# A change to a kernel

A Trainium2 kernel in raw Bass. Each change is traced through the code before it is run; then its result is given, and at the end why.

## The inputs

From the reference program:

~~~python
D_MODEL = 1024
BATCH = 1
SEQ = 128
DEPTH = 2
DEC_BATCH = 1
DEC_SEQ = 512
PAST_LEN = 256
GRID_W = 64
HEAD_DIM = 64
RET_HEADS = 4
RWKV_HEADS = 8
MLSTM_HEADS = 4
RET_W = RET_HEADS * HEAD_DIM
RWKV_W = RWKV_HEADS * HEAD_DIM
MLSTM_W = MLSTM_HEADS * HEAD_DIM
MIX_W = RET_W + RWKV_W + MLSTM_W
RWKV_DECAY_RANK = 64
RWKV_A_RANK = 64
RWKV_GATE_RANK = 128
MLSTM_GATES = 2 * 2 * MLSTM_HEADS
RET_IN = 4 * RET_W
RWKV_IN = 3 * RWKV_W + RWKV_DECAY_RANK + RWKV_A_RANK + RWKV_GATE_RANK
MLSTM_IN = 4 * MLSTM_W + MLSTM_GATES
IN_COLS = RET_IN + RWKV_IN + MLSTM_IN
CHUNK = 128
ROPE_BASE = 10000.0
PEER_HEADS = 8
PEER_NKEYS = 128
PEER_EXPERTS = PEER_NKEYS * PEER_NKEYS
PEER_QDIM = 256
PEER_HALF = PEER_QDIM // 2
PEER_TOPK = 16
PEER_BLOCK = 128
DEEPNORM_ALPHA = (2 * DEPTH) ** 0.25
DEEPNORM_BETA = (8 * DEPTH) ** -0.25
LN_EPS = 1e-5
kernel_name = 'hybrid_ret_rwkv7_mlstm_peer_dit_step'
~~~

The reference program's inputs, by name, type and shape:

~~~text
x_prompt: float32 [1, 128, 1024]
x_sample: float32 [1, 512, 1024]
c: float32 [1, 1024]
state_ret: float32 [1, 2, 2, 4, 64, 64]
state_rwkv: float32 [1, 2, 2, 8, 64, 64]
state_mlstm_c: float32 [1, 2, 2, 4, 64, 64]
state_mlstm_n: float32 [1, 2, 2, 4, 64]
state_mlstm_m: float32 [1, 2, 2, 4]
c_ctx: float32 [1024]
w_mod: float32 [2, 1024, 6144]
b_mod: float32 [2, 6144]
w_in: float32 [2, 1024, 3856]
w_out: float32 [2, 1024, 1024]
ret_decay: float32 [2, 2, 4]
ret_gn: float32 [2, 2, 256]
rwkv_mu: float32 [2, 1792]
rwkv_w0: float32 [2, 2, 512]
rwkv_w_up: float32 [2, 2, 64, 512]
rwkv_a0: float32 [2, 2, 512]
rwkv_a_up: float32 [2, 2, 64, 512]
rwkv_g_up: float32 [2, 128, 512]
rwkv_kk: float32 [2, 512]
rwkv_ka: float32 [2, 512]
rwkv_rk: float32 [2, 512]
rwkv_gn: float32 [2, 2, 512]
mlstm_conv: float32 [2, 3, 512]
mlstm_gate_bias: float32 [2, 2, 2, 4]
mlstm_gn: float32 [2, 2, 256]
ln1: float32 [2, 2, 1024]
ln2: float32 [2, 2, 1024]
peer_wq: float32 [2, 1024, 2048]
peer_keys: float32 [2, 8, 2, 128, 128]
peer_u: float32 [2, 16384, 1024]
peer_v: float32 [2, 16384, 1024]
~~~

## The kernel

This version passes the check below. Parts that the changes do not touch are left out, as marked.

~~~python
from contextlib import ExitStack
import concourse.bass as bass
from concourse import mybir
P = 128
D_MODEL = 1024
KC = D_MODEL // P
NT = 5
TOK = NT * P
LAT = TOK - P
DEPTH = 2
HD = 64
CT_RW = 14
CT = CT_RW + 4
COLS = 1 + P + 1 + LAT + 1
IN = COLS - 2
TM = 1552
ML_V, ML_O, GATES = 1024, 1280, 1536
TOPK = 16
NB = 64
NBATCH = TOK // NB
GRP = 4
NGRP = P // GRP
NPRM = 46
EPS = 1e-5
# ... lines 25 to 30 stand in the diff
ds = bass.ds
def tile(nc, ctx, name, shape, dt=F32):
    return ctx.enter_context(nc.sbuf_tensor(f"{name}_{nc.next_id()}", shape, dt))
class Chain:
    def __init__(self, eng, sem):
        self.eng, self.sem, self.n = eng, sem, 0
    def inc(self, ins):
        self.n += 1
        ins.then_inc(self.sem, 1)
    def sync(self):
        self.eng.wait_ge(self.sem, self.n)
    def __call__(self, ins):
        self.inc(ins)
        self.sync()
class Phase:
    def __init__(self, nc, sems):
        self.nc, self.names, self.ctx = nc, sems.split(), ExitStack()
    def __enter__(self):
        self.s = {n: self.ctx.enter_context(self.nc.semaphore(f"{n}_{self.nc.next_id()}")) for n in self.names}
        return self
    def __exit__(self, *a):
        self.ctx.close()
    def sem(self, n):
        return self.s[n]
    def sb(self, name, shape, dt=F32):
        return tile(self.nc, self.ctx, name, shape, dt)
    def meet(self):
        nums = [h.num for h in self.s.values()]
        self.nc.gpsimd.sem_clear(range(min(nums), max(nums) + 1))
        self.nc.all_engine_barrier()
# ... lines 61 to 65 left out
def of_layer(ap, layer):
    names = " ".join("abcdefg"[:len(ap.shape) - 1])
    rest = names.split()
    return ap[ds(layer, 1)].rearrange(f"l {names} -> (l {rest[0]}) {' '.join(rest[1:])}")
def tile_cols(t):
    return 1 if isinstance(t, int) else t * P + 2
def load_all(nc, loads):
    with Phase(nc, "loaded") as ph:
        with nc.Block() as block:
            @block.sync
            def _(sp):
                for dst, src in loads:
                    sp.dma_start(dst, src).then_inc(ph.sem("loaded"), 16)
                sp.wait_ge(ph.sem("loaded"), 16 * len(loads))
        ph.meet()
def build(nc, D):
    with ExitStack() as ctx:
        def sb(name, shape, dt=F32):
            return tile(nc, ctx, name, shape, dt)
        PS = ctx.enter_context(nc.psum_tensor("PS", [P, 8, 512], F32))
        ident = sb("ident", [P, P])
        ones = sb("ones", [P, P])
        modT = sb("modT", [P, NT, 32])
        grow = sb("grow", [2, 2, D_MODEL])
        selc = sb("selc", [2, 2, P])
        X = D["x_work"]
        load_all(nc, [(ident[:], D["c_ident"]), (ones[:], D["c_ones"]), (selc[:], D["c_selc"]), (X, D["x"])])
        with nc.Fori(0, DEPTH) as layer:
            modulation(nc, D, layer, modT, grow, PS, ident)
            with ExitStack() as mixer:
                def mb(name, shape, dt=F32):
                    return tile(nc, mixer, name, shape, dt)
                B = {"chan": mb("chan", [P, CT, COLS]),
                     "tokm": mb("tokm", [P, NT, TM]),
                     "prm": mb("prm", [P, NPRM])}
                with nc.sbuf_tensor("hT", [P, KC, TOK], F32) as hT:
                    normalise(nc, X, hT, modT, 0, PS, ident)
                    project_in(nc, D, layer, hT, B, PS)
                B["kkn"] = mb("kkn", [P, 4, IN])
                B["gates"] = mb("gates", [P, NT, 16])
                prepare(nc, D, layer, B, PS)
                B["Y"] = mb("Y", [P, NT, D_MODEL])
# ... lines 108 to 119 stand in the diff
    with Phase(nc, "cond_loaded bias_loaded w0_loaded w1_loaded w2_loaded silu_ready w_used rows_ready cols_ready mod_ready") as ph:
        S = ph.sem
        cond = ph.sb("cond", [P, KC, 2])
        scond = ph.sb("scond", [P, KC, 2])
        bmod = ph.sb("bmod", [2, 6 * D_MODEL])
        mrow = ph.sb("mrow", [2, 6 * D_MODEL])
        wm = ph.sb("wm", [P, NW, HALF])
        with nc.Block() as block:
            @block.sync
            def _(sp):
                sp.dma_start(cond[:], D["cond"]).then_inc(S("cond_loaded"), 16)
                sp.dma_start(bmod[:], of_layer(D["b_mod"], layer)).then_inc(S("bias_loaded"), 16)
                for i in range(16):
                    hf, kc = divmod(i, 8)
                    if i >= NW:
                        sp.wait_ge(S("w_used"), i - NW + 1)
                    sp.dma_start(wm[:, i % NW, :], of_layer(D["w_mod"], layer)[kc * P:(kc + 1) * P, hf * HALF:(hf + 1) * HALF]).then_inc(S(f"w{i % NW}_loaded"), 16)
            @block.scalar
            def _(act):
                act.wait_ge(S("cond_loaded"), 16)
                act.activation(scond[:], cond[:], ACT.Silu).then_inc(S("silu_ready"), 1)
            @block.tensor
            def _(pe):
                pe.wait_ge(S("silu_ready"), 1)
                for i in range(16):
                    hf, kc = divmod(i, 8)
                    pe.wait_ge(S(f"w{i % NW}_loaded"), 16 * (i // NW + 1))
# ... lines 147 to 153 left out
                for k, sec in enumerate((0, 1, 3, 4)):
                    for c in range(KC):
                        j = k * KC + c
                        mm = pe.transpose(PS[:, 6, 2 * j:2 * j + 2],
                                          mrow[:, (sec * KC + c) * P:(sec * KC + c + 1) * P], ident[0:2, 0:2])
                mm.then_inc(S("cols_ready"), 1)
            @block.vector
            def _(dve):
                dve.wait_ge(S("bias_loaded"), 16)
                for hf in range(2):
                    dve.wait_ge(S("w_used"), 8 * hf + 8)
                    dve.tensor_tensor(mrow[:, hf * HALF:(hf + 1) * HALF], PS[0:2, 0:6, :].rearrange("p b n -> p (b n)"),
                                      bmod[:, hf * HALF:(hf + 1) * HALF], ALU.add).then_inc(S("rows_ready"), 1)
                dve.wait_ge(S("rows_ready"), 2)
                dve.tensor_copy(grow[:, 0, :], mrow[:, 2 * D_MODEL:3 * D_MODEL]).then_inc(S("mod_ready"), 1)
                dve.tensor_copy(grow[:, 1, :], mrow[:, 5 * D_MODEL:6 * D_MODEL]).then_inc(S("mod_ready"), 1)
                dve.wait_ge(S("cols_ready"), 1)
                cols = PS[:, 6, 0:64].rearrange("p (j c) -> p c j", c=2)
                dve.tensor_copy(modT[:, 0, :], cols[:, 0, :]).then_inc(S("mod_ready"), 1)
                dve.tensor_copy(modT[:, 1:NT, :], bc(cols[:, 1, :], 1, NT - 1)).then_inc(S("mod_ready"), 1)
                dve.wait_ge(S("mod_ready"), 4)
                for c in (8, 24):
                    dve.tensor_scalar(modT[:, :, c:c + 8], modT[:, :, c:c + 8], 1.0, None, ALU.add).then_inc(S("mod_ready"), 1)
                dve.wait_ge(S("mod_ready"), 6)
        ph.meet()
def normalise(nc, X, hT, modT, first, PS, ident):
    with Phase(nc, "x_loaded var_ready root_ready norm_ready turned dve_step done") as ph:
        S = ph.sem
        x = ph.sb("nx", [P, D_MODEL])
        xn = ph.sb("nxn", [P, D_MODEL])
        st = ph.sb("nst", [P, 2, 6])
        mv = ph.sb("nmv", [P, 4])
        with nc.Fori(0, NT) as t:
            with nc.Block() as block:
                @block.sync
                def _(sp):
                    sp.dma_start(x[:], of_layer(X, t)).then_inc(S("x_loaded"), 16)
                @block.vector
                def _(dve):
# ... lines 193 to 198 left out
                    dve.tensor_scalar(mv[:, 2:3], mv[:, 1:2], EPS, None, ALU.add).then_inc(S("var_ready"), 1)
                    dve.wait_ge(S("root_ready"), 1)
                    ch(dve.reciprocal(mv[:, 3:4], mv[:, 2:3]))
                    dve.tensor_scalar(xn[:], x[:], mv[:, 0:1], mv[:, 3:4], ALU.subtract, ALU.mult).then_inc(S("norm_ready"), 1)
                @block.scalar
                def _(act):
                    act.wait_ge(S("var_ready"), 1)
                    act.activation(mv[:, 2:3], mv[:, 2:3], ACT.Sqrt).then_inc(S("root_ready"), 1)
                    act.wait_ge(S("turned"), 1)
                    m = modT[:, ds(t, 1), :].rearrange("p a j -> p (a j)")
                    for k in range(KC):
                        act.activation(hT[:, k, ds(t * P, P)], PS[:, k // 4, (k % 4) * P:(k % 4 + 1) * P], ACT.Identity,
                                       scale=m[:, first + 8 + k:first + 9 + k], bias=m[:, first + k:first + k + 1]).then_inc(S("done"), 1)
                    act.wait_ge(S("done"), KC)
                @block.tensor
                def _(pe):
                    pe.wait_ge(S("norm_ready"), 1)
                    for k in range(KC):
                        mm = pe.transpose(PS[:, k // 4, (k % 4) * P:(k % 4 + 1) * P], xn[:, k * P:(k + 1) * P], ident[:])
                    mm.then_inc(S("turned"), 1)
            ph.meet()
def project_in(nc, D, layer, hT, B, PS):
    chan, tokm, prm = B["chan"], B["tokm"], B["prm"]
    with Phase(nc, "prm_loaded pads_zero wa_loaded wb_loaded acc_ready acc_read ta_loaded tb_loaded tacc_ready tacc_read") as ph:
        S = ph.sem
        wt = ph.sb("wt", [P, 2, KC, P])
# ... lines 225 to 228 left out
        with nc.Block() as block:
            @block.sync
            def _(sp):
                sp.dma_start(prm[:], of_layer(D["prm"], layer)).then_inc(S("prm_loaded"), 16)
                sp.wait_ge(S("prm_loaded"), 16)
                with sp.Fori(0, CT // 2) as i:
                    for b in range(2):
                        sp.wait_ge(S("acc_ready"), i * 2 + b + 1)
                        sp.dma_start(wt[:, b], of_layer(of_layer(D["w_ch"], layer), i * 2 + b)).then_inc(S(WL[b]), 16)
                w_tm = of_layer(D["w_tm"], layer)
                for i, w in enumerate(widths):
                    if i >= 2:
                        sp.wait_ge(S("tacc_ready"), NT * (i - 1))
                    sp.dma_start(wk[:, i % 2, :, 0:w], w_tm[:, :, i * 512:i * 512 + w]).then_inc(S(TL[i % 2]), 16)
            @block.gpsimd
            def _(pool):
                for c in (0, 1 + P, COLS - 1):
                    pool.memset(chan[:, :, c:c + 1], 0.0).then_inc(S("pads_zero"), 1)
                pool.wait_ge(S("pads_zero"), 3)
            @block.tensor
            def _(pe):
                pe.sem_inc(S("acc_ready"), 2)
# ... lines 251 to 270 left out
            def _(act):
                act.sem_inc(S("acc_read"), 4)
                with act.Fori(0, CT // 2) as i:
                    for b in range(2):
                        act.wait_ge(S("acc_ready"), i * 2 + b + 3)
                        act.activation(chan[:, ds(i * 2 + b, 1), P + 2:P + 2 + LAT].rearrange("p a n -> p (a n)"),
                                       PS[:, 2 * b, :], ACT.Copy).then_inc(S("acc_read"), 1)
                        act.activation(chan[:, ds(i * 2 + b, 1), 1:P + 1].rearrange("p a n -> p (a n)"),
                                       PS[:, 2 * b + 1, 0:P], ACT.Copy).then_inc(S("acc_read"), 1)
                act.wait_ge(S("acc_read"), 4 + 2 * CT)
            @block.vector
            def _(dve):
                n = 0
                for i, w in enumerate(widths):
                    for t in range(NT):
                        dve.wait_ge(S("tacc_ready"), n + 1)
                        dve.tensor_copy(tokm[:, t, i * 512:i * 512 + w], PS[:, 4 + n % 4, 0:w]).then_inc(S("tacc_read"), 1)
                        n += 1
                dve.wait_ge(S("tacc_read"), n)
        ph.meet()
def prepare(nc, D, layer, B, PS):
    chan, tokm, prm, kkn, gates = B["chan"], B["tokm"], B["prm"], B["kkn"], B["gates"]
    with Phase(nc, "c_loaded shifted conv_ready silu_done low_done key_ready square_ready sums_ready root_ready z_ready ln_ready dve_step act_step") as ph:
        S = ph.sem
# ... lines 295 to 307 left out
        with nc.Block() as block:
            @block.sync
            def _(sp):
                for dst, src in loads:
                    sp.dma_start(dst, src).then_inc(S("c_loaded"), 16)
            @block.vector
            def _(dve):
# ... lines 315 to 318 left out
                dve.tensor_tensor(rw[:, :, 1:IN + 1], rw[:, :, 1:IN + 1], tmp[:], ALU.add).then_inc(S("shifted"), 1)
# ... lines 320 to 326 left out
                dve.tensor_tensor(t0, t0, t1, ALU.add).then_inc(S("conv_ready"), 1)
                dve.wait_ge(S("c_loaded"), 16 * len(loads))
                dve.tensor_tensor(gates[:], tokm[:, :, GATES:TM], bc(gbias[:], 1, NT), ALU.add).then_inc(S("z_ready"), 1)
# ... lines 330 to 376 left out
            def _(pe):
                pe.wait_ge(S("square_ready"), 1)
                pe.wait_ge(S("c_loaded"), 16 * len(loads))
                for i in range(8):
                    a = (0, 321)[i % 2]
                    n = (321, IN - 321)[i % 2]
                    pe.matmul(PS[:, i, 0:n], blk[:], t2[:, i // 2, a:a + n], start=True, stop=True).then_inc(S("sums_ready"), 1)
        ph.meet()
def rwkv(nc, D, layer, B, PS, ident, ones):
    with ExitStack() as ctx:
        def sb(name, shape, dt=F32):
            return tile(nc, ctx, name, shape, dt)
# ... lines 389 to 402 left out
        with Phase(nc, "zeroed") as ph:
            with nc.Block() as block:
                @block.gpsimd
                def _(pool):
                    pool.memset(W["state"][:], 0.0).then_inc(ph.sem("zeroed"), 1)
                    pool.memset(B["Y"][:], 0.0).then_inc(ph.sem("zeroed"), 1)
                    pool.wait_ge(ph.sem("zeroed"), 2)
# ... lines 410 to 415 left out
def rwkv_tiles(nc, B, W, PS, ident, ones, tiles):
# ... lines 417 to 427 left out
    with Phase(nc, "cur_ready z_ready a_ready vt_turned sg_ready rate_ready vt_ready cum_ready exp_ready feat_ready "
                   "tok_turned tok_ready g_ready g_read l_ready inv_start pow_ready pow_dve pow_act merge_ready merge_act merge_dve "
                   "lm_ready rh_ready rhn_ready sa_ready sas_ready y_ready chunk_done dve_step") as ph:
        S = ph.sem
        with nc.Block() as block:
            @block.scalar
            def _(act):
                for d in range(2):
# ... lines 436 to 438 left out
                    act.activation(low[:], chan[:, 12, ds(c0, P)], ACT.Copy).then_inc(S("cur_ready"), 1)
                    act.activation(v[:], chan[:, 8:12, ds(c0, P)], ACT.Copy).then_inc(S("cur_ready"), 1)
# ... lines 441 to 447 left out
                    act.activation(vt[:], PS[:, 2, :], ACT.Copy).then_inc(S("vt_ready"), 1)
# ... lines 449 to 455 left out
                    act.activation(btk[:], PS[:, 6, :], ACT.Copy).then_inc(S("tok_ready"), 1)
                    act.activation(ktk[:], PS[:, 7, :], ACT.Copy).then_inc(S("tok_ready"), 1)
                    for k in range(3):
                        act.wait_ge(S("pow_ready"), 4 * d + k + 1)
                        act.activation(E[:], bank2(0), ACT.Copy).then_inc(S("pow_act"), 1)
                        act.activation(ET[:], bank2(2), ACT.Copy).then_inc(S("pow_act"), 1)
                    for k in range(3):
                        act.wait_ge(S("merge_ready"), 6 * d + 2 * k + 1)
                        act.activation(E[:], bank2(0), ACT.Copy).then_inc(S("merge_act"), 1)
                    act.wait_ge(S("rh_ready"), d + 1)
                    act.activation(by_parity(RH[:], HD), halves(0), ACT.Copy, scale=-1.0).then_inc(S("rhn_ready"), 1)
                    act.wait_ge(S("sa_ready"), d + 1)
                    act.activation(SA[:], PS[:, 2, :], ACT.Copy).then_inc(S("sas_ready"), 1)
            @block.vector
            def _(dve):
                ch = Chain(dve, S("dve_step"))
                for d in range(2):
# ... lines 473 to 483 left out
                    last = P - 1 if d == 0 else 0
# ... lines 485 to 631 left out
        def sb(name, shape, dt=F32):
            return tile(nc, ctx, name, shape, dt)
# ... lines 634 to 648 left out
                def _(pool):
                    pool.memset(W["state"][:], 0.0).then_inc(S("zeroed"), 1)
                    pool.memset(W["m"][:], 0.0).then_inc(S("zeroed"), 1)
                    pool.memset(W["va"][:], 1.0).then_inc(S("zeroed"), 1)
                    pool.wait_ge(S("zeroed"), 3)
                @block.scalar
                def _(act):
                    act.activation(W["rdec"][:], W["rdec"][:], ACT.Exp).then_inc(S("lg_ready"), 1)
                    act.wait_ge(S("dist_ready"), 1)
                    act.activation(W["wret"][:], W["wret"][:], ACT.Exp).then_inc(S("w_ready"), 1)
                    act.activation(W["fret"][:], W["fret"][:], ACT.Exp).then_inc(S("w_ready"), 1)
                    act.wait_ge(S("w_ready"), 2)
# ... lines 661 to 678 left out
def linear_tiles(nc, B, W, PS, ident, ones, tiles):
# ... lines 680 to 688 left out
    with Phase(nc, "cur_ready v_ready qk_turned qk_ready b_ready diag_ready cb_ready logs_ready w_ready s_ready sc_ready "
                   "sct_turned sct_ready o_ready u_ready chunk_done dve_step") as ph:
        S = ph.sem
        with nc.Block() as block:
            @block.gpsimd
            def _(pool):
                for d in range(2):
                    if d:
                        pool.wait_ge(S("chunk_done"), d)
                    for i, c0 in enumerate((512, ML_V)):
                        pool.tensor_copy(va[:, 4 * i:4 * i + 4, 0:HD], tokm[:, ds(tiles[d], 1), c0:c0 + 256].rearrange("p a (h n) -> p (a h) n", h=4)).then_inc(S("v_ready"), 1)
            @block.scalar
            def _(act):
                for d in range(2):
# ... lines 703 to 707 left out
                    act.activation(qT[:, 2:4, :], chan[:, 14:16, ds(c0, P)], ACT.Copy).then_inc(S("cur_ready"), 1)
                    act.activation(kT[:, 2:4, :], chan[:, 16:18, ds(c0, P)], ACT.Copy).then_inc(S("cur_ready"), 1)
                    act.wait_ge(S("qk_turned"), d + 1)
                    act.activation(qT[:, 0:2, :], heads(4, P)[:, 0:2, :], ACT.Copy).then_inc(S("qk_ready"), 1)
                    act.activation(kT[:, 0:2, :], heads(4, P)[:, 2:4, :], ACT.Copy).then_inc(S("qk_ready"), 1)
                    act.wait_ge(S("logs_ready"), d + 1)
                    act.activation(Dm[:], Dm[:], ACT.Exp).then_inc(S("w_ready"), 1)
                    act.activation(sm[:], sm[:], ACT.Exp).then_inc(S("w_ready"), 1)
                    act.wait_ge(S("sct_turned"), d + 1)
                    act.activation(SCT[:], PS[:, 4:6, :].rearrange("p b (h n) -> p (b h) n", n=P), ACT.Copy).then_inc(S("sct_ready"), 1)
            @block.vector
            def _(dve):
                ch = Chain(dve, S("dve_step"))
                for d in range(2):
# ... lines 722 to 724 left out
                    dve.tensor_tensor(diag[:], bc(ident[:], 1, 4), bc(c[:], 2, P), ALU.mult).then_inc(S("diag_ready"), 1)
# ... lines 726 to 738 left out
                    dve.wait_ge(S("w_ready"), 2 * d + 2)
# ... lines 740 to 751 left out
                    dve.wait_ge(S("o_ready"), d + 1)
# ... lines 753 to 773 left out
            def _(pe):
                for d in range(2):
# ... lines 776 to 802 left out
                    mm.then_inc(S("o_ready"), 1)
# ... lines 804 to 810 left out
def post_norm_dve(dve, S, ch, t, x, st, mv, lnr):
# ... lines 812 to 815 left out
    dve.tensor_scalar(mv[:, 2:3], mv[:, 1:2], EPS, None, ALU.add).then_inc(S("var_ready"), 1)
# ... lines 817 to 820 left out
    dve.tensor_tensor(t[:], t[:], lnr[:, 1, :], ALU.add).then_inc(S("row_ready"), 1)
def mix_out(nc, D, layer, B, X, grow, selc, PS, ident):
    with ExitStack() as ctx:
        def sb(name, shape, dt=F32):
            return tile(nc, ctx, name, shape, dt)
# ... lines 826 to 835 left out
def mix_tile(nc, B, W, X, grow, selc, PS, ident, t, cond):
# ... lines 837 to 839 left out
    with Phase(nc, "x_loaded stored cur_ready rk_ready heads_ready gate_ready gb_ready gbs_ready hvar_ready hroot_ready mix_ready "
                   "turned T_ready out_ready var_ready root_ready row_ready dve_step") as ph:
        S = ph.sem
        with nc.Block() as block:
            @block.sync
            def _(sp):
                sp.dma_start(x[:], of_layer(X, t)).then_inc(S("x_loaded"), 16)
                sp.wait_ge(S("row_ready"), 1)
                sp.dma_start(of_layer(X, t), y[:]).then_inc(S("stored"), 16)
                sp.wait_ge(S("stored"), 16)
            @block.scalar
            def _(act):
                act.activation(W["glow"][:], chan[:, 13, ds(c0, P)], ACT.Copy).then_inc(S("cur_ready"), 1)
                act.activation(v[:], chan[:, 8:12, ds(c0, P)], ACT.Copy).then_inc(S("cur_ready"), 1)
# ... lines 854 to 857 left out
                act.activation(gb[:], PS[:, 4:6, :].rearrange("p b n -> p (b n)"), ACT.Copy).then_inc(S("gbs_ready"), 1)
# ... lines 859 to 861 left out
                act.activation(T[:], PS[:, 6:8, :].rearrange("p b (k n) -> p (b k) n", n=P), ACT.Copy).then_inc(S("T_ready"), 1)
# ... lines 863 to 887 left out
            def _(dve):
# ... lines 889 to 898 left out
                dve.tensor_scalar(W["var"][:], W["var"][:], 1.0 / HD, EPS, ALU.mult, ALU.add).then_inc(S("hvar_ready"), 1)
# ... lines 900 to 919 left out
def route(nc, D, layer, h2T, PS, ident):
    with ExitStack() as ctx:
        def sb(name, shape, dt=F32):
            return tile(nc, ctx, name, shape, dt)
# ... lines 924 to 942 left out
def queries(nc, D, layer, h2T, scores, iota, PS):
    with Phase(nc, "k_loaded wa_loaded wb_loaded acc_ready q_ready s_ready s_read") as ph:
        S = ph.sem
        wt = ph.sb("wt", [P, 2, KC, P])
# ... lines 947 to 949 left out
        with nc.Block() as block:
            @block.sync
            def _(sp):
                sp.dma_start(keys[:], of_layer(D["keys"], layer)).then_inc(S("k_loaded"), 16)
                sp.dma_start(iota[:], D["c_iota"]).then_inc(S("k_loaded"), 16)
                with sp.Fori(0, 8) as i:
                    for b in range(2):
                        sp.wait_ge(S("acc_ready"), i * 2 + b + 1)
                        sp.dma_start(wt[:, b], of_layer(of_layer(D["wq"], layer), i * 2 + b)).then_inc(S(WL[b]), 16)
            @block.tensor
            def _(pe):
                pe.sem_inc(S("acc_ready"), 2)
# ... lines 962 to 977 left out
            def _(act):
                act.sem_inc(S("q_ready"), 4)
                with act.Fori(0, 8) as i:
                    for b in range(2):
                        act.wait_ge(S("acc_ready"), i * 2 + b + 3)
                        act.wait_ge(S("s_ready"), i * 2 + b + 1)
                        act.activation(qT[:, b, P:TOK], PS[:, 2 * b, :], ACT.Copy).then_inc(S("q_ready"), 1)
                        act.activation(qT[:, b, 0:P], PS[:, 2 * b + 1, 0:P], ACT.Copy).then_inc(S("q_ready"), 1)
            @block.vector
            def _(dve):
                dve.sem_inc(S("s_read"), 4)
                dve.sem_inc(S("s_ready"), 2)
# ... lines 990 to 997 left out
def top_tile(nc, ph, K, scores, slots, iota, PS, ident, t):
    S = ph.sem
    NEG = -3.0e38
    with nc.Block() as block:
        @block.scalar
        def _(act):
            act.activation(K["s"][:], scores[:, ds(t, 1), :, :].rearrange("p a g n -> p (a g) n"), ACT.Copy).then_inc(S("cur_ready"), 1)
            act.wait_ge(S("e_ready"), 1)
            act.activation(K["tv"][:], K["tv"][:], ACT.Exp).then_inc(S("exp_ready"), 1)
            act.wait_ge(S("turned"), 1)
            act.activation(slots[:, :, ds(t * P, P)], PS[:, 0, 0:3 * P].rearrange("p (a n) -> p a n", a=3), ACT.Copy).then_inc(S("done"), 1)
            act.wait_ge(S("done"), 1)
        @block.vector
        def _(dve):
            ch = Chain(dve, S("dve_step"))
            def top16(src, work, val, idx, n):
# ... lines 1014 to 1018 left out
                for g in range(n):
                    ch.inc(dve.match_replace(work[:, g, :], val[:, g, 0:8], src[:, g, :], NEG))
# ... lines 1021 to 1031 left out
            ch(dve.tensor_tensor(K["cand"][:].rearrange("p h (i j) -> p h i j", i=TOPK),
                                 bc(v2[:, :, 0, :], 3, TOPK), bc(v2[:, :, 1, :], 2, TOPK), ALU.add))
            top16(K["cand"], K["cand2"], K["tv"], K["ti"], 8)
            ch.inc(dve.tensor_copy(K["sum"][:], K["tv"][:, :, 0]))
            ch.inc(dve.tensor_scalar(K["hi"][:], K["ti"][:], 4, None, ALU.logical_shift_right))
            ch(dve.tensor_scalar(K["lo"][:], K["ti"][:], 15, None, ALU.bitwise_and))
            dve.tensor_tensor(K["tv"][:], K["tv"][:], bc(K["sum"][:], 2, TOPK), ALU.subtract).then_inc(S("e_ready"), 1)
            ch.inc(dve.tensor_copy(K["hl"][:, 0], K["hi"][:]))
            ch(dve.tensor_copy(K["hl"][:, 1], K["lo"][:]))
            i2 = K["if"][:].rearrange("p (h x) k -> p h x k", x=2)
            one4 = K["one"][:].rearrange("p (h k) r -> p h k r", h=8)
            for x in range(2):
                ch(dve.tensor_tensor(K["one"][:], bc(K["hl"][:, x].rearrange("p h k -> p (h k)"), 2, TOPK), bc(iota[:, 0:TOPK], 1, P), ALU.is_equal))
                ch(dve.tensor_tensor(one4, one4, bc(i2[:, :, x, :], 2, TOPK), ALU.mult))
                ch(dve.tensor_reduce(K["sl"][:, x, :], K["one"][:], AX, ALU.add))
            dve.wait_ge(S("exp_ready"), 1)
            ch(dve.tensor_reduce(K["sum"][:], K["tv"][:], AX, ALU.add))
# ... lines 1049 to 1051 left out
        def _(pe):
            pe.wait_ge(S("slots_ready"), 1)
            for i in range(3):
                mm = pe.transpose(PS[:, 0, i * P:(i + 1) * P], K["sl"][:, i, :], ident[:])
            mm.then_inc(S("turned"), 1)
    ph.meet()
def spread(nc, D, ph, cur, A, Bh, Wt, slots, iota, PS, n):
    S = ph.sem
    with nc.Block() as block:
        @block.scalar
        def _(act):
            act.activation(cur[:], slots[:, :, ds(n * NB, NB)], ACT.Copy).then_inc(S("cur_ready"), 1)
            for q in range(NB // 4):
                act.wait_ge(S("w_ready"), q + 1)
                act.activation(Wt[:, :, 4 * q:4 * q + 4], PS[:, q % 8, :].rearrange("p (t e) -> p e t", t=4), ACT.Copy).then_inc(S("w_read"), 1)
        @block.vector
        def _(dve):
            dve.wait_ge(S("cur_ready"), 1)
            for t in range(NB):
                if t % 8 == 0:
                    dve.tensor_tensor(Bh[:, t:t + 8, :], bc(cur[:, 1, t:t + 8], 2, P), bc(iota[:], 1, 8), ALU.is_equal).then_inc(S("b_ready"), 1)
                if t >= 16 and t % 4 == 0:
                    dve.wait_ge(S("w_ready"), t // 4 - 3)
                dve.tensor_scalar(A[:, t % 16, :], iota[:], cur[:, 0, t:t + 1], cur[:, 2, t:t + 1], ALU.is_equal, ALU.mult).then_inc(S("a_ready"), 1)
        @block.tensor
        def _(pe):
            for t in range(NB):
                if t % 8 == 0:
                    pe.wait_ge(S("b_ready"), t // 8 + 1)
                if t >= 32 and t % 4 == 0:
                    pe.wait_ge(S("w_read"), t // 4 - 7)
                pe.wait_ge(S("a_ready"), t + 1)
                mm = pe.matmul(PS[:, (t // 4) % 8, (t % 4) * P:(t % 4 + 1) * P], A[:, t % 16, :], Bh[:, t, :], start=True, stop=True)
                if t % 4 == 3:
                    mm.then_inc(S("w_ready"), 1)
        @block.sync
        def _(sp):
            sp.wait_ge(S("w_read"), NB // 4)
# ... lines 1090 to 1166 stand in the diff
            return tile(nc, ctx, name, shape, dt)
        W = {n: sb("f_" + n, s) for n, s in {"x": [P, D_MODEL], "y": [P, D_MODEL], "ln": [P, 2, D_MODEL], "st": [P, 2, 6], "mv": [P, 4]}.items()}
        load_all(nc, [(W["ln"][:], row_bc(D["ln2"], layer))])
        finish_tile(nc, W, ffn, X, grow, selc, PS, 0, 0)
        with nc.Fori(1, NT) as t:
            finish_tile(nc, W, ffn, X, grow, selc, PS, t, 1)
def finish_tile(nc, W, ffn, X, grow, selc, PS, t, cond):
    x, y = W["x"], W["y"]
    with Phase(nc, "x_loaded gb_ready var_ready root_ready row_ready stored dve_step") as ph:
        S = ph.sem
        with nc.Block() as block:
            @block.sync
            def _(sp):
                sp.dma_start(x[:], of_layer(X, t)).then_inc(S("x_loaded"), 16)
                sp.wait_ge(S("row_ready"), 1)
                sp.dma_start(of_layer(X, t), y[:]).then_inc(S("stored"), 16)
                sp.wait_ge(S("stored"), 16)
            @block.tensor
            def _(pe):
                for i in range(2):
                    mm = pe.matmul(PS[:, i, :], selc[:, cond, :], grow[:, 1, i * 512:(i + 1) * 512], start=True, stop=True)
                mm.then_inc(S("gb_ready"), 1)
            @block.scalar
            def _(act):
                act.wait_ge(S("var_ready"), 1)
                act.activation(W["mv"][:, 2:3], W["mv"][:, 2:3], ACT.Sqrt).then_inc(S("root_ready"), 1)
            @block.vector
            def _(dve):
                ch = Chain(dve, S("dve_step"))
                dve.wait_ge(S("gb_ready"), 1)
                f = ffn[:, ds(t, 1), :].rearrange("p a n -> p (a n)")
                ch(dve.tensor_tensor(y[:], f, PS[:, 0:2, :].rearrange("p b n -> p (b n)"), ALU.mult))
                dve.wait_ge(S("x_loaded"), 16)
                ch(dve.scalar_tensor_tensor(y[:], x[:], ALPHA, y[:], ALU.mult, ALU.add))
                post_norm_dve(dve, S, ch, y, x, W["st"], W["mv"], W["ln"])
        ph.meet()
def constants(np):
# ... lines 1204 to 1227 left out
    C["c_cos"] = np.cos(ang).reshape(NT - 1, P, 32).transpose(1, 0, 2)
    C["c_sin"] = np.sin(ang).reshape(NT - 1, P, 32).transpose(1, 0, 2)
    return {n: np.ascontiguousarray(a, dtype=np.float32) for n, a in C.items()}
def layouts(np, I):
    L = DEPTH
    def cols(a, n):
        return a.reshape(L, n, P).transpose(0, 2, 1)
    A = {}
    A["x"] = np.concatenate([I["x_prompt"].reshape(1, P, D_MODEL), I["x_sample"].reshape(NT - 1, P, D_MODEL)])
# ... lines 1237 to 1267 left out
def kernel(**inputs):
# ... lines 1269 to 1274 left out
    D = {n: nc.dram_tensor(n, a.shape, F32, kind="ExternalInput").ap() for n, a in arrays.items()}
    D |= {n: nc.dram_tensor(n, s, F32).ap() for n, s in SCRATCH.items()}
    D |= {n: nc.dram_tensor(n, s, F32, kind="ExternalOutput").ap() for n, s in OUTS.items()}
# ... lines 1278 to 1285 left out
~~~

## The check

Each version is built for the chip and then run in the instruction-level simulator with its race detector on. The run must end, and the outputs must be finite and agree with the reference within bounds. A version can fail by a data race, a semaphore race, a deadlock, NaN or inf, wrong values, a read of memory that it has not written, or a refusal by the build. The simulator fills memory that was never written with NaN and refuses most reads of bytes that still belong to an earlier tile.

## Change 1, to the kernel above

~~~diff
--- before.py
+++ after.py
@@ -25,6 +25,7 @@
 ALPHA = (2 * DEPTH) ** 0.25
 F32 = mybir.dt.float32
 U32 = mybir.dt.uint32
+F32R = mybir.dt.float32r
 ALU = mybir.AluOpType
 ACT = mybir.ActivationFunctionType
 AX = mybir.AxisListType.X
@@ -108,12 +109,16 @@
                 rwkv(nc, D, layer, B, PS, ident, ones)
                 linear(nc, D, layer, B, PS, ident, ones)
                 mix_out(nc, D, layer, B, X, grow, selc, PS, ident)
-            with nc.sbuf_tensor("h2T", [P, KC, TOK], F32) as h2T:
-                normalise(nc, X, h2T, modT, 16, PS, ident)
-                route(nc, D, layer, h2T, PS, ident)
-                with nc.sbuf_tensor("ffn", [P, NT, D_MODEL], F32) as ffn:
-                    experts(nc, D, layer, h2T, ffn, PS)
-                    finish(nc, D, layer, ffn, X, grow, selc, PS)
+            with ExitStack() as ex:
+                hh, hl = tile(nc, ex, "hh", [P, KC, TOK], F32R), tile(nc, ex, "hl", [P, KC, TOK], F32R)
+                with ExitStack() as choice:
+                    h2T = tile(nc, choice, "h2T", [P, KC, TOK])
+                    normalise(nc, X, h2T, modT, 16, PS, ident)
+                    route(nc, D, layer, h2T, PS, ident)
+                    split_rows(nc, h2T, hh, hl, PS)
+                ffn = tile(nc, ex, "ffn", [P, NT, D_MODEL])
+                experts(nc, D, layer, hh, hl, ffn, PS)
+                finish(nc, D, layer, ffn, X, grow, selc, PS)
         load_all(nc, [(D["y"], X)])
 def modulation(nc, D, layer, modT, grow, PS, ident):
     NW, HALF = 3, 3 * D_MODEL
@@ -1090,77 +1095,153 @@
             sp.dma_start(of_layer(D["wts"], n), Wt[:]).then_inc(S("stored"), 16)
             sp.wait_ge(S("stored"), 16)
     ph.meet()
-def experts(nc, D, layer, h2T, ffn, PS):
-    with Phase(nc, "u0_loaded u1_loaded v0_loaded v1_loaded g0_loaded g1_loaded acc_zero h_ready h_read act_ready w_ready o_ready o_read") as ph:
+def split_rows(nc, src, hi, lo, PS):
+    with Phase(nc, "hi_ready lo_ready") as ph:
+        with nc.Block() as block:
+            @block.scalar
+            def _(act):
+                for k in range(KC):
+                    act.activation(hi[:, k, :], src[:, k, :], ACT.Copy).then_inc(ph.sem("hi_ready"), 1)
+            @block.vector
+            def _(dve):
+                for k in range(KC):
+                    dve.wait_ge(ph.sem("hi_ready"), k + 1)
+                    dve.tensor_tensor(lo[:, k, :], src[:, k, :], hi[:, k, :].bitcast(F32), ALU.subtract).then_inc(ph.sem("lo_ready"), 1)
+                dve.wait_ge(ph.sem("lo_ready"), KC)
+        ph.meet()
+def experts(nc, D, layer, hh, hl, ffn, PS):
+    SEMS = ("u0_loaded u1_loaded v0_loaded v1_loaded g_loaded uhi_ready u_split vhi_ready v_split h_ready gelu_ready "
+            "wf_ready whi_ready w_split o_ready o_read")
+    with Phase(nc, SEMS) as ph:
         S = ph.sem
-        u = ph.sb("u", [P, 2, GRP, KC, P])
-        v = ph.sb("v", [P, 2, GRP, D_MODEL])
-        g = ph.sb("g", [P, 2, NBATCH, GRP, NB])
-        ge = ph.sb("ge", [P, 2, TOK])
-        w = ph.sb("w", [P, GRP, TOK])
+        u = ph.sb("u", [P, 2, KC * P])
+        uh, ul = ph.sb("uh", [P, 2, KC, P], F32R), ph.sb("ul", [P, 2, KC, P], F32R)
+        v = ph.sb("v", [P, 2, D_MODEL])
+        vh, vl = ph.sb("vh", [P, GRP, D_MODEL], F32R), ph.sb("vl", [P, GRP, D_MODEL], F32R)
+        g = ph.sb("g", [P, NBATCH, GRP, NB])
+        ge, wf = ph.sb("ge", [P, 2, TOK]), ph.sb("wf", [P, 2, TOK])
+        wh, wl = ph.sb("wh", [P, GRP, TOK], F32R), ph.sb("wl", [P, GRP, TOK], F32R)
+        ut, pv, wts = of_layer(D["ut"], layer), of_layer(D["pv"], layer), D["wts"]
+        OT = 2 * NT
         with nc.Block() as block:
+            @block.sync
+            def _(sp):
+                with sp.Fori(0, NGRP) as i:
+                    for e in range(GRP):
+                        sp.wait_ge(S("u_split"), i * GRP + e + 1)
+                        sp.dma_start(u[:, e % 2, :], of_layer(ut, i)[:, e, :]).then_inc(S(f"u{e % 2}_loaded"), 16)
+                        sp.wait_ge(S("v_split"), i * GRP + e + 1)
+                        sp.dma_start(v[:, e % 2, :], pv[:, ds(i * GRP + e, 1), :].rearrange("p a n -> p (a n)")).then_inc(S(f"v{e % 2}_loaded"), 16)
+                        if e == 0:
+                            sp.wait_ge(S("wf_ready"), i * GRP + 2)
+                            sp.dma_start(g[:], wts[:, :, ds(i * GRP, GRP), :].rearrange("n p e t -> p n e t")).then_inc(S("g_loaded"), 16)
+            @block.tensor
+            def _(pe):
+                def hidden(i, e):
+                    pe.wait_ge(S("u_split"), i * GRP + e + 3)
+                    pe.wait_ge(S("gelu_ready"), (i * GRP + e) * 2 + 2)
+                    b, n = e % 2, 0
+                    for k in range(KC):
+                        for wt, x in ((uh, hh), (uh, hl), (ul, hh)):
+                            pe.matmul(PS[:, 2 * b, :], wt[:, b, k, :], x[:, k, P:TOK], start=(n == 0), stop=(n == 3 * KC - 1))
+                            mm = pe.matmul(PS[:, 2 * b + 1, 0:P], wt[:, b, k, :], x[:, k, 0:P], start=(n == 0), stop=(n == 3 * KC - 1))
+                            n += 1
+                    mm.then_inc(S("h_ready"), 1)
+                def outputs(i):
+                    pe.wait_ge(S("w_split"), i * GRP + GRP + 2)
+                    pe.wait_ge(S("v_split"), i * GRP + GRP + 2)
+                    for o in range(OT):
+                        pe.wait_ge(S("o_read"), i * OT + 1 + (o - 3 if o >= 4 else 0))
+                        n, cols = 0, slice((o % 2) * 512, (o % 2 + 1) * 512)
+                        for e in range(GRP):
+                            toks = slice((o // 2) * P, (o // 2 + 1) * P)
+                            for wt, x in ((wh, vh), (wh, vl), (wl, vh)):
+                                mm = pe.matmul(PS[:, 4 + o % 4, :], wt[:, e, toks], x[:, e, cols], start=(n == 0), stop=(n == 3 * GRP - 1))
+                                n += 1
+                        mm.then_inc(S("o_ready"), 1)
+                hidden(0, 0)
+                with pe.Fori(0, NGRP - 1) as i:
+                    for e in range(1, GRP):
+                        hidden(i, e)
+                    hidden(i + 1, 0)
+                    outputs(i)
+                for e in range(1, GRP):
+                    hidden(NGRP - 1, e)
+                outputs(NGRP - 1)
+            @block.scalar
+            def _(act):
+                def u_hi(i, e):
+                    act.wait_ge(S(f"u{e % 2}_loaded"), i * 32 + 16 * (e // 2) + 16)
+                    act.wait_ge(S("h_ready"), i * GRP + e + 1)
+                    act.activation(uh[:, e % 2].rearrange("p k n -> p (k n)"), u[:, e % 2, :], ACT.Copy).then_inc(S("uhi_ready"), 1)
+                def step(i, e, last=False):
+                    if not last:
+                        u_hi(i + (e + 1) // GRP, (e + 1) % GRP)
+                    act.wait_ge(S("h_ready"), i * GRP + e + 3)
+                    act.wait_ge(S("wf_ready"), i * GRP + e + 1)
+                    b = e % 2
+                    act.activation(ge[:, b, P:TOK], PS[:, 2 * b, :], ACT.Gelu).then_inc(S("gelu_ready"), 1)
+                    act.activation(ge[:, b, 0:P], PS[:, 2 * b + 1, 0:P], ACT.Gelu).then_inc(S("gelu_ready"), 1)
+                    act.wait_ge(S(f"v{b}_loaded"), i * 32 + 16 * (e // 2) + 16)
+                    act.wait_ge(S("o_ready"), i * OT + 1)
+                    act.activation(vh[:, e, :], v[:, b, :], ACT.Copy).then_inc(S("vhi_ready"), 1)
+                    act.wait_ge(S("wf_ready"), i * GRP + e + 3)
+                    act.activation(wh[:, e, :], wf[:, b, :], ACT.Copy).then_inc(S("whi_ready"), 1)
+                act.sem_inc(S("gelu_ready"), 4)
+                u_hi(0, 0)
+                step(0, 0)
+                with act.Fori(0, NGRP - 1) as i:
+                    for e in range(1, GRP):
+                        step(i, e)
+                    step(i + 1, 0)
+                for e in range(1, GRP):
+                    step(NGRP - 1, e, last=(e == GRP - 1))
             @block.gpsimd
             def _(pool):
-                pool.memset(ffn[:], 0.0).then_inc(S("acc_zero"), 1)
-                pool.wait_ge(S("acc_zero"), 1)
+                pool.memset(ffn[:], 0.0).then_inc(S("o_read"), 1)
+                pool.sem_inc(S("h_ready"), 2)
+                pool.sem_inc(S("o_ready"), 1)
+            @block.vector
+            def _(dve):
+                def u_lo(i, e):
+                    dve.wait_ge(S("uhi_ready"), i * GRP + e + 1)
+                    b = e % 2
+                    dve.tensor_tensor(ul[:, b].rearrange("p k n -> p (k n)"), u[:, b, :], uh[:, b].rearrange("p k n -> p (k n)").bitcast(F32),
+                                      ALU.subtract).then_inc(S("u_split"), 1)
+                def add_outputs(i):
+                    dve.wait_ge(S("o_read"), i * OT + 1)
+                    for o in range(OT):
+                        dve.wait_ge(S("o_ready"), i * OT + o + 2)
+                        acc = ffn[:, o // 2, (o % 2) * 512:(o % 2 + 1) * 512]
+                        dve.tensor_tensor(acc, acc, PS[:, 4 + o % 4, :], ALU.add).then_inc(S("o_read"), 1)
+                def step(i, e, last=False):
+                    b = e % 2
+                    if not last:
+                        u_lo(i + (e + 1) // GRP, (e + 1) % GRP)
+                    if e == 0 and not isinstance(i, int):
+                        add_outputs(i - 1)
+                    dve.wait_ge(S("gelu_ready"), (i * GRP + e) * 2 + 6)
+                    dve.wait_ge(S("g_loaded"), i * 16 + 16)
+                    dve.wait_ge(S("w_split"), i * GRP + e + 1)
+                    dve.tensor_tensor(wf[:, b, :].rearrange("p (n t) -> p n t", t=NB), ge[:, b, :].rearrange("p (n t) -> p n t", t=NB),
+                                      g[:, :, e, :], ALU.mult).then_inc(S("wf_ready"), 1)
+                    dve.wait_ge(S("vhi_ready"), i * GRP + e + 1)
+                    dve.tensor_tensor(vl[:, e, :], v[:, b, :], vh[:, e, :].bitcast(F32), ALU.subtract).then_inc(S("v_split"), 1)
+                    dve.wait_ge(S("whi_ready"), i * GRP + e + 1)
+                    dve.tensor_tensor(wl[:, e, :], wf[:, b, :], wh[:, e, :].bitcast(F32), ALU.subtract).then_inc(S("w_split"), 1)
+                for name in ("u_split", "v_split", "wf_ready", "w_split"):
+                    dve.sem_inc(S(name), 2)
+                u_lo(0, 0)
+                step(0, 0)
+                with dve.Fori(0, NGRP - 1) as i:
+                    for e in range(1, GRP):
+                        step(i, e)
+                    step(i + 1, 0)
+                for e in range(1, GRP):
+                    step(NGRP - 1, e, last=(e == GRP - 1))
+                add_outputs(NGRP - 1)
+                dve.wait_ge(S("o_read"), NGRP * OT + 1)
         ph.meet()
-        with nc.Fori(0, NGRP // 2) as i:
-            with nc.Block() as block:
-                @block.sync
-                def _(sp):
-                    for b in range(2):
-                        sp.dma_start(u[:, b], of_layer(of_layer(D["ut"], layer), i * 2 + b)).then_inc(S(f"u{b}_loaded"), 16)
-                        sp.dma_start(g[:, b], D["wts"][:, :, ds((i * 2 + b) * GRP, GRP), :].rearrange("n p e t -> p n e t")).then_inc(S(f"g{b}_loaded"), 16)
-                        sp.dma_start(v[:, b], of_layer(D["pv"], layer)[:, ds((i * 2 + b) * GRP, GRP), :]).then_inc(S(f"v{b}_loaded"), 16)
-                @block.tensor
-                def _(pe):
-                    for b in range(2):
-                        pe.wait_ge(S(f"u{b}_loaded"), 16)
-                        for e in range(GRP):
-                            n = b * GRP + e
-                            if n >= 2:
-                                pe.wait_ge(S("h_read"), 2 * n - 2)
-                            for k in range(KC):
-                                pe.matmul(PS[:, 2 * (n % 2), :], u[:, b, e, k, :], h2T[:, k, P:TOK], start=(k == 0), stop=(k == KC - 1))
-                                mm = pe.matmul(PS[:, 2 * (n % 2) + 1, 0:P], u[:, b, e, k, :], h2T[:, k, 0:P], start=(k == 0), stop=(k == KC - 1))
-                            mm.then_inc(S("h_ready"), 1)
-                        pe.wait_ge(S("w_ready"), GRP * (b + 1))
-                        pe.wait_ge(S(f"v{b}_loaded"), 16)
-                        for o in range(2 * NT):
-                            n = b * 2 * NT + o
-                            if n >= 4:
-                                pe.wait_ge(S("o_read"), n - 3)
-                            for e in range(GRP):
-                                mm = pe.matmul(PS[:, 4 + n % 4, :], w[:, e, (o // 2) * P:(o // 2 + 1) * P], v[:, b, e, (o % 2) * 512:(o % 2 + 1) * 512],
-                                               start=(e == 0), stop=(e == GRP - 1))
-                            mm.then_inc(S("o_ready"), 1)
-                @block.scalar
-                def _(act):
-                    for n in range(2 * GRP):
-                        act.wait_ge(S("h_ready"), n + 1)
-                        if n >= 2:
-                            act.wait_ge(S("w_ready"), n - 1)
-                        act.activation(ge[:, n % 2, P:TOK], PS[:, 2 * (n % 2), :], ACT.Gelu).then_inc(S("h_read"), 1)
-                        act.activation(ge[:, n % 2, 0:P], PS[:, 2 * (n % 2) + 1, 0:P], ACT.Gelu).then_inc(S("h_read"), 1)
-                @block.vector
-                def _(dve):
-                    for b in range(2):
-                        dve.wait_ge(S(f"g{b}_loaded"), 16)
-                        for e in range(GRP):
-                            n = b * GRP + e
-                            dve.wait_ge(S("h_read"), 2 * n + 2)
-                            if b:
-                                dve.wait_ge(S("o_ready"), 2 * NT)
-                            dve.tensor_tensor(w[:, e, :].rearrange("p (n t) -> p n t", t=NB), ge[:, n % 2, :].rearrange("p (n t) -> p n t", t=NB),
-                                              g[:, b, :, e, :], ALU.mult).then_inc(S("w_ready"), 1)
-                        for o in range(2 * NT):
-                            n = b * 2 * NT + o
-                            dve.wait_ge(S("o_ready"), n + 1)
-                            acc = ffn[:, o // 2, (o % 2) * 512:(o % 2 + 1) * 512]
-                            if b:
-                                dve.wait_ge(S("o_read"), 2 * NT)
-                            dve.tensor_tensor(acc, acc, PS[:, 4 + n % 4, :], ALU.add).then_inc(S("o_read"), 1)
-            ph.meet()
 def finish(nc, D, layer, ffn, X, grow, selc, PS):
     with ExitStack() as ctx:
         def sb(name, shape, dt=F32):
~~~

### Trace

1. The diff, hunk by hunk.
   - The first hunk adds `F32R`.
   - The second puts `hh` and `hl` ([P, 8, 640] F32R) in an outer stack and `h2T` in an inner one. It calls `split_rows`, then makes `ffn`.
   - The third adds `split_rows` (`hi_ready`, `lo_ready`). It rewrites `experts` as one Block with 16 semaphores, buffers `u uh ul v vh vl g ge wf wh wl`, PSUM banks 0-3 for hidden and 4-7 for outputs, and a `Fori` per engine in place of one `meet` per pair of groups.

2. Space. In `experts`, per partition:
   - persistent tiles: 512+512+640+8192+1024 = 10880 bytes
   - `hh`, `hl`: 40960; `ffn`: 20480
   - `u` 8192; `uh`, `ul` 16384; `v` 8192; `vh`, `vl` 32768
   - `g` 10240; `ge`, `wf` 10240; `wh`, `wl` 20480

   The sum is 178816 of about 212992 bytes, so it fits. During `route` there are 40960 more bytes than before. The body of `route` is left out, so that total cannot be formed.

3. `split_rows`. ACT writes `hi[:, k, :]` and increments `hi_ready`; DVE waits `k + 1`, then writes `lo`. After k = 7 DVE has seen all eight of ACT's increments and waits for its own eight with `dve.wait_ge(ph.sem("lo_ready"), KC)`. Nothing is outstanding at `ph.meet()`, so `h2T` can be freed and `ffn` may take its bytes.

4. Operand rules. Both matmul operands are F32R tiles, written as F32R by an activation or `tensor_tensor`; DVE reads the high part through `bitcast(F32)`. Moving widths are 512 and 128, and each output lies in one bank. All DVE input pairs start at partition 0. Pool touches only `ffn` in SBUF, never PSUM. Is the split accurate enough? hi·hi + hi·lo + lo·hi drops only lo·lo, which is far below either operand's rounding, so values should hold.

5. Seeds: can an increment by another engine meet a wait early?
   - `h_ready` gets 2 from Pool and 1 per hidden from PE. ACT's `u_hi(0, 0)` waits 1. PE's first increment needs `u_split` 3, which needs `uhi_ready` 1, which needs that wait. So Pool's increment comes first.
   - `o_ready` gets 1 from Pool. ACT's `step(0, 0)` waits 1, and PE's first output needs `w_split` 6, which comes after it.
   - `o_read` gets 1 from the memset, and `add_outputs(0)` waits 1 before DVE adds any.
   - The other seeds (`gelu_ready` 4, four of 2) come from the engine that goes on incrementing them. No wait is ambiguous.

6. The u path, n = 4i+e. SP loads slot n%2 after `u_split` n+1, that is 2 + (n-1), so u_lo(n-2) is done; it followed u_hi(n-2). At n=2 the wait is 3, met by u_lo(0). `u_hi(n)` waits `h_ready` n+1 = 2 + (n-1), so hidden(n-2) no longer reads `uh` or `ul`. `hidden(n)` waits `u_split` n+3, so u_lo(n) is done. The load counts i*32 + 16*(e//2) + 16 give 16, 32, 48 for n = 0, 2, 4. Could two loads share a semaphore in flight? No: the later load waits for the split of the earlier.

7. Hidden banks. `hidden(n)` uses banks 2b and 2b+1 after `gelu_ready` 2n+2 = 4 + 2(n-1), so both Gelu reads of n-2 are complete. ACT reads them after `h_ready` n+3. PE and ACT are then on different banks, as the Trainium skill's PSUM page demands when engines overlap. Interleaved groups lie in separate banks, so each `start` clears only its own.

8. ge, wf, wh, wl.
   - Gelu(n) waits `wf_ready` n+1, so wf(n-2) has read `ge`.
   - wf(n) waits `gelu_ready` 2n+6 and `w_split` n+1, so wl(n-2) is done with the slot, and wh(n-2) before it.
   - wh(n) waits `wf_ready` n+3; wl(n) waits `whi_ready` n+1, which also covers DVE's read of its own `wf`.

9. v and g. v(n) loads after `v_split` n+1, so vl(n-2) is complete. `vh[:, e, :]` is rewritten after `o_ready` i*10+1: at i=1 that is 11, the seed plus all ten outputs of group 0. `wh` follows in ACT order behind that wait; `vl` and `wl` follow through `vhi_ready` and `whi_ready`. g(i) loads after `wf_ready` 4i+2, when all products of group i-1 are done.

10. Outputs. `outputs(0)` waits `w_split` and `v_split` 6 = 2+4. For o=4 it waits `o_read` 2, the seed plus the add of o=0, the earlier user of bank 4. For o=9 it waits 7, which covers o=5 in bank 5. For o<4 in group i it waits i*10+1, so every older add is done. `add_outputs(i)` first waits `o_read` i*10+1, so the previous sum in `ffn` has landed before DVE reads it; the Trainium skill's Vector page says a DRAIN alone would not ensure this.

11. Deadlock over the group boundary?
    - SP's g(1) stands before u(5) and needs wf(3). DVE reaches wf(3) after u_lo(4), whose load u(4) stands before g(1).
    - v(4) needs vl(2), which is earlier.
    - ACT step 4: u_hi(5) needs hidden(3). Gelu(4) needs hidden(4), which PE runs before `outputs(0)`. Only then does ACT wait `o_ready` 11.
    - DVE step 4: u_lo(5), then `add_outputs(0)`, which frees banks for `outputs(0)` without needing vh(4).
    - `outputs(0)` needs wl(3), in step 3.

    No cycle appears. Middle groups repeat this with constant offsets.

12. Ends. SP loads 128 of u and v and 32 of g. `u_hi` is skipped only in step (31, 3); hidden covers (0,0), then (i,1..3) and (i+1,0) for i = 0..30, then (31,1..3). Inside DVE's loop `step(i + 1, 0)` calls `add_outputs` for 0..30, assuming a loop value is not an `int`, as `tile_cols` also tests; the call for 31 is explicit. The last `o_read` is 321 = 32*10+1. Last waits reach `h_ready` 130, `gelu_ready` 260, `wf_ready`, `v_split`, `u_split` and `w_split` 130, so no increment is left beside the clear.

13. Access patterns. `u` is flat while the layout of `ut` is left out, so whether `[:, e, :]` is [P, 1024] cannot be read. `pv` and `wts` are sliced as before, one expert at a time for `pv`. The cost in registers of the many loop-value waits is builder behaviour not shown.

14. Weighing. No printed line yields a race, a stuck wait or a wrong index. The riskiest new access is the rewrite of `vh`/`wh` while the previous group's outputs may still be reading them, closed by `act.wait_ge(S("o_ready"), i * OT + 1)`. What remains is a build refusal from the unseen `ut` shape, `route` space or registers. The forecast is a pass.

Verdict before the run: it passes the check (chance of passing: 83 in 100).

### Result

The version passed the check.

## Why change 1 passed

A near version deadlocked:

~~~text
DeadlockException: Deadlock detected!
simulate(): machine quiescent with 6 timeline(s) still parked — deadlock:
  Core 0: SP waits for DVE, DVE waits for ACT, ACT waits for SP.
  The program has branches, so an instruction said to be still to come may never run.
  Core 0: SP is stuck at I-7790 (FusedRegOps, just before kernel.py:1133): wf_ready_6191 (Sem147) is 5 and must be >= 6. DVE I-7173 (EventSemaphore, just before kernel.py:1209) adds 2 on each pass of its loop, and DVE is stuck in that loop at I-7241; 8 more instructions would add to it.
[cut]
~~~

From that version to this one:

~~~diff
--- before.py
+++ after.py
@@ -1129,11 +1129,11 @@
                 with sp.Fori(0, NGRP) as i:
                     for e in range(GRP):
-                        if e == 0:
-                            sp.wait_ge(S("wf_ready"), i * GRP + 2)
-                            sp.dma_start(g[:], wts[:, :, ds(i * GRP, GRP), :].rearrange("n p e t -> p n e t")).then_inc(S("g_loaded"), 16)
                         sp.wait_ge(S("u_split"), i * GRP + e + 1)
                         sp.dma_start(u[:, e % 2, :], of_layer(ut, i)[:, e, :]).then_inc(S(f"u{e % 2}_loaded"), 16)
                         sp.wait_ge(S("v_split"), i * GRP + e + 1)
                         sp.dma_start(v[:, e % 2, :], pv[:, ds(i * GRP + e, 1), :].rearrange("p a n -> p (a n)")).then_inc(S(f"v{e % 2}_loaded"), 16)
+                        if e == 0:
+                            sp.wait_ge(S("wf_ready"), i * GRP + 2)
+                            sp.dma_start(g[:], wts[:, :, ds(i * GRP, GRP), :].rearrange("n p e t -> p n e t")).then_inc(S("g_loaded"), 16)
             @block.tensor
             def _(pe):
~~~

Four engines run ahead of one another through counting semaphores, so SP's queue order could most easily have broken it: a wait placed early holds back every later load. For i = 1, `sp.wait_ge(S("wf_ready"), i * GRP + 2)` needs 6, the seed of 2 plus wf(0) to wf(3). DVE's step (0, 3) runs `u_lo` for expert 4 before wf(3). That needs `uhi_ready` 5, and ACT's `u_hi` for expert 4 needs the third load on `u0_loaded`, count 48. Here SP issues the u and v loads of expert 4 first: they wait `u_split` 5 and `v_split` 5, met by experts 0 to 2. Only then comes the `wf_ready` wait, so wf(3) can happen.

The near version put that wait ahead of the u load. Its message shows SP held with `wf_ready` at 5, which is the seed plus three products, and needing 6, and the ring "SP waits for DVE, DVE waits for ACT, ACT waits for SP". The DVE wait is likely the `uhi_ready` wait and the ACT wait likely `u0_loaded`; the printed message names neither.

The rule comes from the code: SP's waits and loads stand in one stream, so a load behind a wait must not be needed to meet it. Behaviour on a chip: not run.

The trace in hindsight. The forecast was right. Step 11 decided it: "DVE reaches wf(3) after u_lo(4), whose load u(4) stands before g(1)" is the very order that the near version reversed. Recounting the byte sum 178816, the seeds, the per-group offsets and the last counts 130, 260 and 321 confirms them. Step 13 left the layout of `ut` and the register cost open, and step 2 left the space in `route` open; the build and run settle these for this version. Step 4's accuracy claim was reasoned without a printed rule for F32R; the run shows only that the values stay within the check's bounds.

To carry over. When loads with different release conditions share one queue in a software-pipelined loop, take the first group boundary and check that no wait stands ahead of a load that the awaited engine needs, directly or through another engine, before it can make that increment.
